# A change to a kernel

A Trainium2 kernel in raw Bass. Each change is traced through the code before it is run; then its result is given, and at the end why.

## The inputs

From the reference program:

~~~python
D_MODEL = 1024
BATCH = 1
SEQ = 512
DEPTH = 2
DEC_BATCH = 8
DEC_SEQ = 8
PAST_LEN = 4096
PAGE_SIZE = 128
POOL_WIDTH = D_MODEL // 2
POOL_WINDOWS = (2, 4, 8, 16)
POOL_GROUPS = len(POOL_WINDOWS)
POOL_GROUP_DIM = POOL_WIDTH // POOL_GROUPS
POOL_BUF = max(POOL_WINDOWS) - 1
RET_WIDTH = D_MODEL - POOL_WIDTH
RET_HEADS = 4
RET_HEAD_DIM = RET_WIDTH // RET_HEADS
RET_CHUNK = 128
ROPE_BASE = 10000.0
IN_WIDTH = POOL_WIDTH + 4 * RET_WIDTH
N_EXPERT_GROUPS = 4
EXPERTS_PER_GROUP = 4
N_EXPERTS = N_EXPERT_GROUPS * EXPERTS_PER_GROUP
EXPERT_TOP_K = 2
D_EXPERT = D_MODEL // 4
RMS_EPS = 1e-6
GN_EPS = 1e-5
kernel_name = "hybrid_pool_retention_hmoe_step"
_drawn_inputs = setup_inputs
def setup_inputs(seed: int = 0) -> dict:
    key = jax.random.key(seed)
    ks = jax.random.split(key, 20)
    f32 = jnp.float32
    nrm = lambda k, s, sc: jax.random.normal(k, s, f32) * sc
    return {
        "x_prompt": nrm(ks[0], (BATCH, SEQ, D_MODEL), 1.0),
        "x_sample": nrm(ks[1], (DEC_BATCH, DEC_SEQ, D_MODEL), 1.0),
        "cache_pool": nrm(ks[2], (DEPTH, DEC_BATCH, POOL_BUF, POOL_WIDTH), 1.0),
        "state_ret": nrm(ks[3], (DEPTH, DEC_BATCH, RET_HEADS, RET_HEAD_DIM, RET_HEAD_DIM), 0.5),
        "norm_mix": 1.0 + nrm(ks[4], (DEPTH, D_MODEL), 0.02),
        "w_in": nrm(ks[5], (DEPTH, D_MODEL, IN_WIDTH), D_MODEL ** -0.5),
        "w_pool": nrm(ks[6], (DEPTH, POOL_GROUPS, POOL_GROUP_DIM, POOL_GROUP_DIM), POOL_GROUP_DIM ** -0.5),
        "pool_scale": 1.0 + nrm(ks[7], (DEPTH, POOL_WIDTH), 0.1),
        "ret_gn": 1.0 + nrm(ks[8], (DEPTH, RET_WIDTH), 0.02),
        "w_out": nrm(ks[9], (DEPTH, D_MODEL, D_MODEL), D_MODEL ** -0.5),
        "norm_ffn": 1.0 + nrm(ks[10], (DEPTH, D_MODEL), 0.02),
        "w_router_group": nrm(ks[11], (DEPTH, D_MODEL, N_EXPERT_GROUPS), D_MODEL ** -0.5),
        "b_router_group": nrm(ks[12], (DEPTH, N_EXPERT_GROUPS), 0.01),
        "w_router_expert": nrm(ks[13], (DEPTH, D_MODEL, N_EXPERTS), D_MODEL ** -0.5),
        "b_router_expert": nrm(ks[14], (DEPTH, N_EXPERTS), 0.01),
        "w_gate": nrm(ks[15], (DEPTH, N_EXPERTS, D_MODEL, D_EXPERT), D_MODEL ** -0.5),
        "w_up": nrm(ks[16], (DEPTH, N_EXPERTS, D_MODEL, D_EXPERT), D_MODEL ** -0.5),
        "w_down": nrm(ks[17], (DEPTH, N_EXPERTS, D_EXPERT, D_MODEL), D_EXPERT ** -0.5),
        "norm_final": 1.0 + nrm(ks[18], (D_MODEL,), 0.02),
    }
def setup_inputs(seed=0):
    import zlib
    import numpy as np
    out = dict(_drawn_inputs(seed))
    spreads = {}
    factors = {'ret_gn': 3.214, 'b_router_group': 2.782, 'b_router_expert': 11.819, 'norm_final': 8.385}
    for name, (base, spread) in spreads.items():
        noise = np.random.default_rng([zlib.crc32(name.encode()), seed]).standard_normal(out[name].shape)
        drawn = base * np.exp(spread * noise) if base else spread * noise
        out[name] = __import__('jax').numpy.asarray(drawn.astype(out[name].dtype))
    for name, factor in factors.items():
        out[name] = (out[name] * factor).astype(out[name].dtype)
    return out
~~~

## The kernel

This version passes the check below. Parts that the changes do not touch are left out, as marked.

~~~python
from contextlib import ExitStack
import numpy as np
import concourse.bass as bass
from concourse import mybir
ALU = mybir.AluOpType
ACT = mybir.ActivationFunctionType
AX = mybir.AxisListType
F32 = mybir.dt.float32
F32R = mybir.dt.float32r
BF16 = mybir.dt.bfloat16
I32 = mybir.dt.int32
U32 = mybir.dt.uint32
P = 128
D = 1024
SEQ, DECB, DECS, PAST = 512, 8, 8, 4096
NL = 2
KC = D // P
NT = 5
LAST = NT - 1
NSAMP = DECB * DECS
TOK = NT * P
PW = 512
NH = 4
HALF = 64
BUF = 15
IN_W = 5 * PW
NE, NG, EPG = 16, 4, 4
F = 256
UW = 16 + SEQ + DECB * 24
WIN_STEPS, WOUT_STEPS = 5 * KC, 2 * KC
W_STEPS = WIN_STEPS + WOUT_STEPS
ZB = 6
RAW, SPL = 3, 4
LOOP0, LOOP1 = 4, 13
EPS_RMS, EPS_GN = 1e-6, 1e-5
OUT_OF_RANGE = 1000000.0
def constant_tables():
# ... lines 38 to 47 left out
    def decay(chunk):
        i, j = p[None, :], p[:, None]
        same = (i // chunk == j // chunk) & (i >= j)
        e = np.exp(np.maximum(i - j, 0).astype(f)[:, None, :] * log_g[None, :, None])
        return np.where(same[:, None, :], e, 0).astype(f) * scale
    def qdecay(chunk):
        row = np.exp(((p % chunk) + 1.0).astype(f)[None, :] * log_g[:, None])
        return np.broadcast_to(row[None], (P, NH, P))
    def kdecay(chunk):
        return np.exp((chunk - 1.0 - (p % chunk)).astype(f)[:, None] * log_g[None]) * scale
# ... lines 58 to 63 left out
    parts = {
# ... lines 65 to 75 left out
        * np.tile(valid, 2)[:, :, None],
        "valid": valid,
    }
    at, cols, n = {}, [], 0
# ... lines 80 to 87 left out
def build(nc, a, o):
    at, _, _, chunk_decay = constant_tables()
    ncst = max(v[1] for v in at.values())
    ctx = ExitStack()
    with ctx:
        top = [((nc.sbuf_base + 63) // 64) * 64]
        def place(nbytes):
            off = top[0]
            top[0] += (nbytes + 31) // 32 * 32
            assert top[0] <= nc.SBUF_PARTITION_SIZE_BYTES, top[0]
            return off
        def tile(name, shape, dt=F32, off=None):
            size = int(np.prod(shape[1:])) * (2 if dt == BF16 else 4)
            return nc.alloc_sbuf_tensor_at(name, shape, dt, offset=place(size) if off is None else off)
# ... lines 102 to 110 left out
        wrs = tile("wrs", [P, KC, 40], F32R)
# ... lines 112 to 118 left out
        wgu = [tile(f"wgu{s}", [P, KC, 2 * F], off=slot_at[s]) for s in range(3)]
        wdn = [tile(f"wdn{s}", [P, 2, D], off=slot_at[s] + 16 * 1024) for s in range(3)]
# ... lines 121 to 125 left out
        hT = tile("hT", [P, KC, TOK], F32R, off=region)
        lT = tile("lT", [P, KC, TOK], F32R, off=region + 20 * 1024)
# ... lines 128 to 149 left out
        back = [tile(f"back{i}", [P, D], off=shared + 4096 * i) for i in range(2 * NT)]
# ... lines 151 to 153 left out
        def twice(name, i, at1):
            return [tile(f"{name}0", [P, NH, P], off=r12 + 2048 * i), tile(f"{name}1", [P, NH, P], off=region + at1)]
        qT = twice("qT", 0, 8 * 1024)
        kT, qdT, scT, kd, on = (twice(name, 1 + i, 20 * 1024 + 2048 * i) for i, name in enumerate(("kT", "qdT", "scT", "kd", "on")))
        rt = [r12 + 8192]
        def route(name, shape, dt=F32):
            off = rt[0]
            rt[0] += (int(np.prod(shape[1:])) * (2 if dt == BF16 else 4) + 31) // 32 * 32
            assert rt[0] <= r12 + 12 * 1024
            return tile(name, shape, dt, off)
# ... lines 164 to 204 left out
        vb = [tile(f"vb{i}", [P, DECB, P], off=(wa, e0 + 20 * 1024)[i]) for i in range(2)]
        ps = [ctx.enter_context(nc.psum_tensor(f"ps{i}", [P, 512], F32)) for i in range(8)]
        xn_d = nc.dram_tensor("xn_d", (TOK, D), F32).ap()
        y_d = nc.dram_tensor("y_d", (2 * TOK, D), F32).ap()
        def sem(name):
            return ctx.enter_context(nc.semaphore(name))
        ident_ld = sem("ident_ld"); cst_ld = sem("cst_ld"); x_ld = [sem(f"x_ld{t}") for t in range(NT)]; gain_ld = sem("gain_ld")
        small_ld = sem("small_ld"); raw_ld = [sem(f"raw_ld{i}") for i in range(RAW)]
        s0_ld = [sem(f"s0_ld{h}") for h in range(NH)]; gu_ld = [sem(f"gu_ld{i}") for i in range(3)]
        dn_ld = [sem(f"dn_ld{i}") for i in range(3)]; gat = [sem(f"gat{i}") for i in range(3)]
        comb_ld = [sem(f"comb_ld{t}") for t in range(NT)]
        xn_st = [sem(f"xn_st{t}") for t in range(NT)]; upool_st = sem("upool_st"); st_st = sem("st_st")
        s0_st = [sem(f"s0_st{h}") for h in range(NH)]; y_sc = [sem(f"y_sc{i}") for i in range(3)]
        out_st = sem("out_st")
        ready0 = sem("ready0"); sq_done = sem("sq_done"); rms_done = sem("rms_done"); xn_done = sem("xn_done")
        tr_done = sem("tr_done"); hi_done = sem("hi_done"); lo_done = sem("lo_done")
        whi = sem("whi"); wlo = sem("wlo"); wpe = sem("wpe"); zmm = sem("zmm")
# ... lines 222 to 229 left out
        wr_lo = sem("wr_lo"); lg_mm = sem("lg_mm"); gdone = sem("gdone"); gexp = sem("gexp")
# ... lines 231 to 241 left out
        def c(name, *shape):
            v = cst[:, at[name][0]:at[name][1]]
            if len(shape) == 1:
                return v.rearrange("p (a b) -> p a b", a=shape[0])
            if len(shape) == 2:
                return v.rearrange("p (a b c) -> p a b c", a=shape[0], b=shape[1])
            return v
        ident = c("ident")
        OFFS = {"q": 0, "k": 1, "v": 2, "g": 3}
        def zq(t, name):
            return z[:, t, OFFS[name], :]
        def heads(ap):
            return ap.rearrange("p (h d) -> p h d", h=NH)
        def over(ap, n, dim=1):
            v = ap.unsqueeze(dim)
            shape = list(v.shape)
            shape[dim] = n
            return v.to_broadcast(shape)
        ZUSES = [len(range(b, 5 * NT, ZB)) for b in range(ZB)]
        EUSES = [len(range(s, NE, 3)) for s in range(3)]
        def z_there(eng, L, g, t):
            m = 5 * g + t
            eng.wait_ge(zfree[m % ZB], L * ZUSES[m % ZB] + m // ZB + 1)
        def used(L, s, n):
            return n + (L * EUSES[s] + 1)
        def pair(ap, k):
            return ap[:, 2 * k:2 * k + 2, :].rearrange("p a b -> p (a b)")
        def experts(eng, body):
            def at(e):
                body(e, e % 3, tuple((e + d) // 3 for d in (-1, 0, 1)))
            for e in range(LOOP0):
                at(e)
            with eng.Fori(0, (LOOP1 - LOOP0) // 3) as i:
                for j in range(3):
                    body(i * 3 + (LOOP0 + j), (LOOP0 + j) % 3, tuple(i + (LOOP0 + j + d) // 3 for d in (-1, 0, 1)))
            for e in range(LOOP1, NE):
                at(e)
        def first(e):
            return isinstance(e, int) and e == 0
        def final(e):
            return isinstance(e, int) and e == NE - 1
        B_ON, B_Q, B_O, B_KV, B_OT, B_K, B_SC, B_BACK = 0, 1, (2, 3), 4, (5, 7), 6, 7, 3
        B_SKV = ((4, 2), (1, 6))
        B_W = (1, 2, 4, 5, 6, 7, 0, 3, 1, 2)
        def tr_bank(n, i):
            return ps[(4 if n % 2 else 5) + i % 3][:, :]
        def step_done(eng, S):
            L, s = divmod(S, W_STEPS)
            g, k = divmod(s, KC)
            if k < KC - 1:
                eng.wait_ge(wpe, (W_STEPS * L // KC + g) * (KC - 1) + k + 1)
            elif g < 5:
                eng.wait_ge(zmm, 5 * NT * L + NT * (g + 1))
            else:
                eng.wait_ge(xmm, 2 * NT * L + NT * (g - 4))
        block = ctx.enter_context(nc.Block())
        @block.sync
        def _(sp):
            def load_x(t):
                if t < LAST:
                    sp.dma_start(x[:, t, :], a["x_prompt"][0, t * P:(t + 1) * P, :]).then_inc(x_ld[t], 16)
                else:
                    sp.dma_start(x[0:NSAMP, LAST, :], a["x_sample"].rearrange("b s d -> (b s) d")).then_inc(x_ld[LAST], 16)
            def load_gain(n):
                if n:
                    sp.wait_ge(xn_done, 5 * n)
                src = a["norm_final"] if n == 2 * NL else a[("norm_mix", "norm_ffn")[n % 2]][n // 2]
                sp.dma_start(gain[:, :], src.partition_broadcast(P)).then_inc(gain_ld, 16)
            def load_raw(L, s):
                S = W_STEPS * L + s
                if S >= RAW:
                    sp.wait_ge(wlo, S - RAW + 1)
                if s < RAW and L:
                    sp.wait_ge(dpe, 2 * (NE * L - 1))
                if s < WIN_STEPS:
                    g, k = divmod(s, KC)
                    src = a["w_in"][L, k * P:(k + 1) * P, g * PW:(g + 1) * PW]
                else:
                    n, k = divmod(s - WIN_STEPS, KC)
                    src = a["w_out"][L, k * P:(k + 1) * P, n * PW:(n + 1) * PW]
                sp.dma_start(raw[S % RAW][:, :], src).then_inc(raw_ld[S % RAW], 16)
            def load_gu(L, e, s, wait=True):
                if wait:
                    sp.wait_ge(gpe, e * 4 + 4 * (NE * L - 2))
                sp.dma_start(wgu[s][:, :, 0:F], a["w_gate"][L, e].rearrange("(k p) f -> p k f", p=P)).then_inc(gu_ld[s], 16)
                sp.dma_start(wgu[s][:, :, F:2 * F], a["w_up"][L, e].rearrange("(k p) f -> p k f", p=P)).then_inc(gu_ld[s], 16)
            def load_dn(L, e, s, wait=True):
                if wait and not (isinstance(e, int) and NE * L + e == 2):
                    sp.wait_ge(dpe, e * 2 + 2 * (NE * L - 2))
                sp.dma_start(wdn[s][:, :, :], a["w_down"][L, e].rearrange("(k p) d -> p k d", p=P)).then_inc(dn_ld[s], 16)
            def overflow(L):
                v = ov[L]
                sp.wait_ge(most_done, L + 1)
                n = sp.value_load(most[0:1, 0:1], min_val=0, max_val=2 * TOK)
                with sp.If(n > P):
                    sp.wait_ge(dpe, 2 * NE * (L + 1))
                    sp.sem_inc(v["d"], 1)
                    with sp.Fori(1, NT) as turn:
                        with sp.Fori(0, NE) as e:
                            sp.wait_ge(v["d"], turn * NE + e - NE + 1)
                            sp.dma_start(wgu[0][:, :, 0:F], a["w_gate"][L, e].rearrange("(k p) f -> p k f", p=P)).then_inc(v["ld"], 16)
                            sp.dma_start(wgu[0][:, :, F:2 * F], a["w_up"][L, e].rearrange("(k p) f -> p k f", p=P)).then_inc(v["ld"], 16)
                            sp.dma_start(wdn[0][:, :, :], a["w_down"][L, e].rearrange("(k p) d -> p k d", p=P)).then_inc(v["ld"], 16)
                    sp.wait_ge(v["sc"], 16 * (NT - 1) * NE)
                with sp.Else():
                    sp.wait_ge(most_done, L + 1)
            def small_tables(L):
# ... lines 349 to 359 left out
                sp.dma_start(o["new_pool_sample"][L, :, 0:BUF - DECS, :], a["cache_pool"][L, :, DECS:BUF, :]).then_inc(out_st, 16)
            sp.dma_start(cst[:, 0:P], a["cst"][:, 0:P]).then_inc(ident_ld, 16)
            load_x(0)
            load_gain(0)
# ... lines 364 to 369 left out
            for L in range(NL):
                for s in range(RAW, WIN_STEPS):
# ... lines 372 to 376 left out
                    if s == 20:
                        for t in (3, LAST):
                            z_there(sp, L, 0, t)
                        sp.dma_start(o["new_pool_prompt"][L, 0], unat[P - BUF:P, 3, :]).then_inc(upool_st, 16)
                        sp.dma_start(o["new_pool_sample"][L, :, BUF - DECS:BUF, :], unat[0:NSAMP, LAST, :]).then_inc(upool_st, 16)
                for s in range(WIN_STEPS, W_STEPS):
                    load_raw(L, s)
# ... lines 384 to 405 left out
                overflow(L)
                for s in range(3):
                    sp.wait_ge(y_sc[s], 16 * EUSES[s] * (L + 1))
                for i in range(2 * NT):
                    t, k = divmod(i, 2)
                    n = P if t < LAST else NSAMP
                    sp.dma_start(back[i][0:n, :], y_d[k * TOK + t * P:k * TOK + t * P + n, :]).then_inc(comb_ld[t], 16)
            sp.wait_ge(out_st, 16 * NL)
            sp.wait_ge(upool_st, 32 * NL)
            sp.wait_ge(st_st, 16 * NL)
            for h in range(NH):
                sp.wait_ge(s0_st[h], 16 * NL)
        @block.gpsimd
        def _(pool):
            chain = [0]
            def link(ins):
                chain[0] += 1
                ins.then_inc(pool_chain, 1)
                pool.wait_ge(pool_chain, chain[0])
            pool.memset(eps[:, 0:1], EPS_RMS).then_inc(ready0, 1)
            pool.memset(eps[:, 1:2], EPS_GN).then_inc(ready0, 1)
            pool.memset(uT[:, :], 0.0).then_inc(ready0, 1)
            pool.memset(dT[:, SEQ + NSAMP:TOK], 0.0).then_inc(ready0, 1)
            pool.wait_ge(cst_ld, 32)
            def rope_tile(L, t):
                for qk in (0, 1):
# ... lines 432 to 443 left out
            def load_s0(L, h):
                pool.dma_start(s0[h][:, :, :], a["state_ret"][L, :, h].rearrange("b d e -> d b e")).then_inc(s0_ld[h], 16)
            def gate_gain(L, t):
                z_there(pool, L, 4, t)
                pool.tensor_tensor(z[:, t, 3, :], z[:, t, 3, :], gnrow[:, :], ALU.mult).then_inc(sg_done, 1)
            def gather(e):
                s = e % 3
                pool.indirect_dma_start(out=hg[s][:, :], out_offset=None, in_=xn_d,
                                        in_offset=bass.IndirectOffsetOnAxis(ap=tidx[:, e:e + 1], axis=0),
                                        bounds_check=TOK - 1, oob_is_err=False).then_inc(gat[s], 16)
            def scatter(L, e):
                s = e % 3
                pool.wait_ge(yA, NE * L + e + 1)
                pool.wait_ge(yV, NE * L + e + 1)
                pool.indirect_dma_start(out=y_d, out_offset=bass.IndirectOffsetOnAxis(ap=pidx[:, e:e + 1], axis=0),
                                        in_=y[s][:, :], in_offset=None,
                                        bounds_check=2 * TOK - 1, oob_is_err=False).then_inc(y_sc[s], 16)
            for L in range(NL):
# ... lines 462 to 522 left out
                with pool.If(n > P):
# ... lines 524 to 526 left out
                    with pool.Fori(1, NT) as turn:
                        with pool.Fori(0, NE) as e:
# ... lines 529 to 531 left out
                            pool.indirect_dma_start(out=hg[0][:, :], out_offset=None, in_=xn_d,
                                                    in_offset=bass.IndirectOffsetOnAxis(ap=gidx[:, 0:1], axis=0),
                                                    bounds_check=TOK - 1, oob_is_err=False).then_inc(v["g"], 16)
                            pool.wait_ge(v["y"], col - NE + 1)
                            pool.tensor_copy(sidx[:, :], pidx[:, bass.ds(col, 1)])
                            pool.drain()
                            pool.indirect_dma_start(out=y_d, out_offset=bass.IndirectOffsetOnAxis(ap=sidx[:, 0:1], axis=0),
                                                    in_=y[0][:, :], in_offset=None,
                                                    bounds_check=2 * TOK - 1, oob_is_err=False).then_inc(v["sc"], 16)
                            pool.wait_ge(v["sc"], 16 * (col - NE + 1))
                with pool.Else():
                    pool.wait_ge(t_mm, NE * (L + 1))
                pool.wait_ge(t_mm, NE * (L + 1))
        def o_hi(eng, L, t):
            eng.wait_ge(on_tr, NT * L + t + 1)
            eng.activation(hT[:, NH:KC, t * P:(t + 1) * P], heads(ps[B_ON][:, :]), ACT.Copy).then_inc(ohi, 1)
        @block.scalar
        def _(sc):
            chain = [0]
            def norm_root(n, t):
                if n == 0:
                    sc.wait_ge(x_ld[t], 16)
                    sc.wait_ge(ready0, 5)
                elif n % 2:
                    sc.wait_ge(xw, 10 * (n // 2) + NT + t + 1)
                    if t >= 3:
                        sc.wait_ge(s0_st[t - 3], 8 * (n + 1))
                else:
                    sc.wait_ge(comb, 10 * (n // 2 - 1) + 2 * (t + 1))
                sc.activation(xn[n % 2][t][:, :], x[:, t, :], ACT.Square, accum_out=ss[:, t:t + 1]).then_inc(sq_done, 1)
                sc.wait_ge(sq_done, NT * n + t + 1)
                sc.activation(rms[:, t:t + 1], ss[:, t:t + 1], ACT.Sqrt, bias=eps[:, 0:1], scale=1.0 / D).then_inc(rms_done, 1)
            def norm_hi(n, t):
                if n % 2:
                    sc.wait_ge(xn_done, NT * n + t + 1)
                    sc.dma_start(xn_d[t * P:(t + 1) * P, :], xn[1][t][:, :]).then_inc(xn_st[t], 16)
                    if t == 0:
                        for h in range(2, NH):
                            sc.wait_ge(s0_st[h], 8 * (n + 1))
                for half in range(2):
                    i = 2 * t + half
                    sc.wait_ge(tr_done, 10 * n + i + 1)
                    sc.activation(hT[:, 4 * half:4 * half + 4, t * P:(t + 1) * P], tr_bank(n, i).rearrange("p (k c) -> p k c", k=4),
                                  ACT.Copy).then_inc(hi_done, 1)
            def norm(n):
                norm_root(n, 0)
                for t in range(NT):
                    if t + 1 < NT:
                        norm_root(n, t + 1)
                    if n == 0 and t == 1:
                        for s in range(RAW):
                            w_hi(0, s)
                    norm_hi(n, t)
            def w_hi(L, s):
                S = W_STEPS * L + s
                sc.wait_ge(raw_ld[S % RAW], 16 * (S // RAW + 1))
                if S >= SPL:
                    step_done(sc, S - SPL)
                sc.activation(wh[S % SPL][:, :], raw[S % RAW][:, :], ACT.Copy).then_inc(whi, 1)
            def z_evac(L, g, tiles):
                for t in tiles:
                    m = 5 * g + t
                    sc.wait_ge(zmm, 25 * L + m + 1)
                    dst = unat[:, t, :] if g == 0 else z[:, t, g - 1, :]
                    sc.activation(dst, ps[m % ZB][:, :], ACT.Silu if g == 4 else ACT.Copy).then_inc(zfree[m % ZB], 1)
            def gu_hi(L, e, s, n):
                X = NE * L + e
                sc.wait_ge(gu_ld[s], used(L, s, n) * 32)
                for p in range(4):
                    if not first(e):
                        sc.wait_ge(gpe, X * 4 + (p - 3))
                    sc.activation(eh[p][:, :], pair(wgu[s], p), ACT.Copy).then_inc(ghi, 1)
            def dn_hi(L, e, s, n):
                X = NE * L + e
                sc.wait_ge(dn_ld[s], used(L, s, n) * 16)
                for k in range(2):
                    if not first(e):
                        sc.wait_ge(dpe, X * 2 + (k - 1))
                    sc.activation(eh[4 + k][:, :], wdn[s][:, k, :], ACT.Copy).then_inc(dhi, 1)
            def rows_hi(L, e):
                for half in range(2):
                    sc.wait_ge(t_mm, NE * L + e + 1)
                    sc.activation(hgTh[:, 4 * half:4 * half + 4, :], ps[1 + half][:, :].rearrange("p (k c) -> p k c", k=4), ACT.Copy).then_inc(hg_hi, 1)
            def y_evac(L, e, s, n):
                sc.wait_ge(dpe, (NE * L + e) * 2 + 2)
                if L or not (isinstance(n, int) and n == 0):
                    sc.wait_ge(y_sc[s], (used(L, s, n) - 1) * 16)
                sc.activation(y[s][:, 0:512], ps[3][:, :], ACT.Copy).then_inc(yA, 1)
            def expert(L, e, s, n):
                X = NE * L + e
                if not first(e):
                    dn_hi(L, e - 1, (s + 2) % 3, n[0])
                if not final(e):
                    gu_hi(L, e + 1, (s + 1) % 3, n[2])
                sc.wait_ge(gpe, X * 4 + 4)
                sc.activation(act[:, :], ps[0][:, 0:F], ACT.Silu).then_inc(silu_done, 1)
                if not final(e):
# ... lines 629 to 633 left out
            def pool_u(L, g):
                if g or L:
                    sc.wait_ge(d_done, NH * L + g)
                sc.wait_ge(ut_done, NH * L + g + 1)
                samp = uT[:, 16 + SEQ:].rearrange("p (b w) -> p b w", b=DECB)
                sc.activation(uT[:, 16:16 + SEQ], ps[6][:, :], ACT.Copy).then_inc(uT_done, 1)
                sc.activation(samp[:, :, 16:24], ps[7][:, 0:NSAMP].rearrange("p (b s) -> p b s", b=DECB), ACT.Copy).then_inc(uT_done, 1)
                sc.activation(samp[:, :, 1:16], ps[7][:, P:P + DECB * BUF].rearrange("p (b s) -> p b s", b=DECB), ACT.Copy).then_inc(uT_done, 1)
            def pool_hi(L, g):
                sc.wait_ge(small_ld, 128 * (L + 1))
                sc.wait_ge(yp_done, NH * L + g + 1)
                sc.activation(hP[:, g, 0:SEQ], ps[6][:, :], ACT.Copy, scale=pscale[:, g:g + 1]).then_inc(phi, 1)
                sc.activation(hP[:, g, SEQ:TOK], ps[7][:, 0:P], ACT.Copy, scale=pscale[:, g:g + 1]).then_inc(phi, 1)
            def qk_evac(L, t):
                if t == 0:
                    sc.wait_ge(upool_st, 32 * (L + 1))
                sc.wait_ge(qk_tr, NT * L + t + 1)
                sc.activation(qT[t % 2][:, :, :], heads(ps[B_Q][:, :]), ACT.Copy).then_inc(qk_ev, 1)
                sc.activation(kT[t % 2][:, :, :], heads(ps[B_K][:, :]), ACT.Copy).then_inc(qk_ev, 1)
            def key_decay(L, t):
                sc.wait_ge(rope, NT * L + t + 1)
                if t >= 2:
                    sc.wait_ge(kv_mm, LAST * L + t - 1)
                for h in range(NH):
                    last = sc.activation(kd[t % 2][:, h, :], zq(t, "k")[:, h * P:(h + 1) * P], ACT.Copy,
                                         scale=c("kdec", 2)[:, int(t == LAST), h:h + 1])
                last.then_inc(kd_done, 1)
            for L in range(NL):
# ... lines 662 to 664 left out
                norm(2 * L)
                for s in range(RAW, WIN_STEPS + SPL):
                    w_hi(L, s)
                    g, k = divmod(s, KC)
                    if k == 5 and g:
                        pool_u(L, g - 1)
                    if k == 2 and g:
                        if g >= 2:
                            pool_hi(L, g - 2)
                        if g == 5:
                            qk_evac(L, 0)
                        z_evac(L, g - 1, (0, 2, 4) if g < 5 else range(NT))
                sc.wait_ge(cst_ld, 32)
                key_decay(L, 0)
                for t in range(NT):
# ... lines 680 to 697 left out
                norm(2 * L + 1)
                sc.wait_ge(lgT_mm, 2 * L + 1)
                sc.activation(lgT[0:40, 0:TOK // 2], ps[7][0:40, 0:TOK // 2], ACT.Copy).then_inc(lgT_ev, 1)
                sc.wait_ge(gdone, L + 1)
                sc.activation(gex[:, :, :], gd[:, :, :], ACT.Exp).then_inc(gexp, 1)
# ... lines 703 to 740 left out
        def pool_mix(pe, L, g):
            pe.wait_ge(d_done, NH * L + g + 1)
            pe.matmul(ps[6][:, :], wpool[:, g, :], dT[:, 0:SEQ], start=True, stop=True)
            pe.matmul(ps[7][:, 0:P], wpool[:, g, :], dT[:, SEQ:TOK], start=True, stop=True).then_inc(yp_done, 1)
        def on_t(pe, L, t):
            pe.wait_ge(on_done, NT * L + t + 1)
            if t:
                pe.wait_ge(olo, NT * L + t)
            for h in range(NH):
                last = pe.transpose(ps[B_ON][:, h * P:(h + 1) * P], on[t % 2][:, h, :], ident)
            last.then_inc(on_tr, 1)
        @block.tensor
        def _(pe):
            def transposes(n, t):
                pe.wait_ge(ident_ld, 16)
                pe.wait_ge(xn_done, NT * n + t + 1)
                for half in range(2):
                    i = 2 * t + half
                    if i >= 3:
                        pe.wait_ge(lo_done, 10 * n + i - 2)
                    for k in range(4):
                        last = pe.transpose(tr_bank(n, i)[:, k * P:(k + 1) * P], xn[n % 2][t][:, (4 * half + k) * P:(4 * half + k + 1) * P], ident)
                    last.then_inc(tr_done, 1)
            def three(out, hi_l, lo_l, hi_r, lo_r, first, final):
                pe.matmul(out, hi_l, hi_r, start=first, stop=False)
                pe.matmul(out, hi_l, lo_r, start=False, stop=False)
                return pe.matmul(out, lo_l, hi_r, start=False, stop=final)
            def rows_t(s):
                for k in range(KC):
                    last = pe.transpose(ps[1 + k // 4][:, (k % 4) * P:(k % 4 + 1) * P], hg[s][:, k * P:(k + 1) * P], ident)
                return last
            def act_t():
                for k in range(2):
                    last = pe.transpose(ps[5][:, k * P:(k + 1) * P], act[:, k * P:(k + 1) * P], ident)
                return last
            def expert(L, e, s, n):
                X = NE * L + e
# ... lines 778 to 795 left out
            def down(L, e, s):
                X = NE * L + e
# ... lines 798 to 801 left out
                for k in range(2):
                    pe.wait_ge(dlo, X * 2 + (k + 1))
                    for m in range(2):
                        cols = slice(m * 512, (m + 1) * 512)
                        last = three(ps[3 + m][:, :], actTh[:, k, :], actTl[:, k, :], eh[4 + k][:, cols],
                                     dnl[s][:, k, cols], k == 0, k == 1)
                    last.then_inc(dpe, 1)
            def win_mm(L, s, t):
                g, k = divmod(s, KC)
                S, m = W_STEPS * L + s, 5 * g + t
                pe.wait_ge(wlo, S + 1)
                if k == 0 and m >= ZB:
                    z_there(pe, L, (m - ZB) // 5, (m - ZB) % 5)
                last = three(ps[m % ZB][:, :], hT[:, k, t * P:(t + 1) * P], lT[:, k, t * P:(t + 1) * P],
                             wh[S % SPL][:, :], wl[S % SPL][:, :], k == 0, k == KC - 1)
                if k == KC - 1:
                    last.then_inc(zmm, 1)
                elif t == LAST:
                    last.then_inc(wpe, 1)
            def wout_mm(L, s, t):
                n, k = divmod(s, KC)
                S, m = W_STEPS * L + WIN_STEPS + s, 5 * n + t
                pe.wait_ge(wlo, S + 1)
                if k == 0 and m >= 8:
                    pe.wait_ge(xw, 10 * L + m - 7)
                h, l = (hP, lP) if k < NH else (hT, lT)
                last = three(ps[B_W[m]][:, :], h[:, k, t * P:(t + 1) * P], l[:, k, t * P:(t + 1) * P],
                             wh[S % SPL][:, :], wl[S % SPL][:, :], k == 0, k == KC - 1)
                if k == KC - 1:
                    last.then_inc(xmm, 1)
                elif t == LAST:
                    last.then_inc(wpe, 1)
            def qk_t(L, t):
                T = NT * L + t
                pe.wait_ge(rope, T + 1)
                if t:
                    pe.wait_ge(qk_ev, 2 * T)
                    pe.wait_ge(qd_done, T)
                for h in range(NH):
                    pe.transpose(ps[B_Q][:, h * P:(h + 1) * P], zq(t, "q")[:, h * P:(h + 1) * P], ident)
                for h in range(NH):
                    last = pe.transpose(ps[B_K][:, h * P:(h + 1) * P], zq(t, "k")[:, h * P:(h + 1) * P], ident)
                last.then_inc(qk_tr, 1)
            def back(L, i):
                pe.wait_ge(o_ev, 2 * L + i + 1)
                for h in (2 * i, 2 * i + 1):
                    last = pe.transpose(ps[B_BACK][:, h * P:(h + 1) * P], scT[1][:, h, :], ident)
                if i:
                    last.then_inc(o_back, 1)
            for L in range(NL):
                transposes(2 * L, 0)
                for t in range(NT):
                    if t + 1 < NT:
                        transposes(2 * L, t + 1)
                    pe.wait_ge(lo_done, 10 * 2 * L + 2 * (t + 1))
                    for s in range(RAW):
                        win_mm(L, s, t)
                for s in range(RAW, WIN_STEPS):
# ... lines 860 to 862 left out
                    if g and k == 1:
                        if g == 1:
                            for t in range(NT):
                                z_there(pe, L, 0, t)
                            pe.wait_ge(small_ld, 128 * (L + 1))
                            pe.wait_ge(cst_ld, 32)
                        else:
                            pe.wait_ge(plo, 8 * L + 2 * (g - 1))
# ... lines 871 to 880 left out
                for t in range(NT):
                    T = NT * L + t
# ... lines 883 to 946 left out
                    for t in range(NT):
                        wout_mm(L, s, t)
                for t in range(NT + 2):
                    if t < NT:
                        for s in range(2 * KC - SPL, 2 * KC):
                            wout_mm(L, s, t)
                    if t >= 2:
                        transposes(2 * L + 1, t - 2)
                pe.wait_ge(lo_done, 10 * (2 * L + 2))
                pe.wait_ge(wr_lo, L + 1)
                for i in range(2):
                    cols = slice(i * TOK // 2, (i + 1) * TOK // 2)
                    out = ps[(7, 0)[i]]
                    for k in range(KC):
                        if k:
                            pe.matmul(out[0:20, 0:TOK // 2], wrs[:, k, 0:20], lT[:, k, cols], start=False, stop=False)
                        last = pe.matmul(out[0:40, 0:TOK // 2], wrs[:, k, :], hT[:, k, cols], start=(k == 0), stop=(k == KC - 1))
                        if k == 0:
                            pe.matmul(out[0:20, 0:TOK // 2], wrs[:, k, 0:20], lT[:, k, cols], start=False, stop=False)
                    last.then_inc(lgT_mm, 1)
                pe.wait_ge(lgT_ev, 2 * (L + 1))
                for t in range(NT):
                    last = pe.transpose(ps[3][:, 40 * t:40 * t + 40], lgT[0:40, t * P:(t + 1) * P], ident[0:40, 0:40])
                last.then_inc(lg_mm, 1)
                pe.wait_ge(taken_done, L + 1)
                for t in range(NT):
# ... lines 973 to 981 left out
                last.then_inc(tab_mm, 1)
                pe.wait_ge(gat[0], 16 * used(L, 0, 0))
                rows_t(0).then_inc(t_mm, 1)
                experts(pe, lambda e, s, n: expert(L, e, s, n))
# ... lines 986 to 1011 left out
        def o_lo(ve, L, t):
            ve.wait_ge(ohi, NT * L + t + 1)
            dst = (slice(None), slice(NH, KC), slice(t * P, (t + 1) * P))
            ve.tensor_tensor(lT[dst], heads(ps[B_ON][:, :]), hT[dst].bitcast(F32), ALU.subtract).then_inc(olo, 1)
        def x_add(ve, L, n, t):
            m = 5 * n + t
            ve.wait_ge(xmm, 10 * L + m + 1)
            v = x[:, t, n * 512:(n + 1) * 512]
            ve.tensor_tensor(v, v, ps[B_W[m]][:, :], ALU.add).then_inc(xw, 1)
        def routing(ve, L, link, gu_lo):
            def col(i):
                return small[:, i, :]
            def wide(ap, n):
                return ap.unsqueeze(2).to_broadcast([P, NT, n])
            def first_of(vals, best, hot):
                link(ve.tensor_tensor(key[:, :, :], vals, wide(best, 4), ALU.is_ge))
                link(ve.tensor_tensor(key[:, :, :], key[:, :, :], c("rank4", NT), ALU.mult))
                link(ve.tensor_reduce(col(9), key[:, :, :], AX.X, ALU.max))
                link(ve.tensor_tensor(hot, key[:, :, :], wide(col(9), 4), ALU.is_equal))
# ... lines 1031 to 1037 left out
            G = lg[:, :, 0:4]
# ... lines 1039 to 1074 left out
            ve.tensor_tensor(atslot[:, :, :], over(c("before"), 2 * NT), in_turn[:, :].unsqueeze(2).to_broadcast([P, 2 * NT, P]), ALU.is_equal)
# ... lines 1076 to 1093 left out
        def _(ve):
            chain = [0]
            def link(ins):
                chain[0] += 1
                ins.then_inc(dve_chain, 1)
                ve.wait_ge(dve_chain, chain[0])
            def norm_lo(n, t):
                for half in range(2):
                    i = 2 * t + half
                    ve.wait_ge(hi_done, 10 * n + i + 1)
                    dst = (slice(None), slice(4 * half, 4 * half + 4), slice(t * P, (t + 1) * P))
                    ve.tensor_tensor(lT[dst], tr_bank(n, i).rearrange("p (k c) -> p k c", k=4), hT[dst].bitcast(F32),
                                     ALU.subtract).then_inc(lo_done, 1)
            def norm(n, add=None):
                if add:
                    add(0)
                ve.wait_ge(gain_ld, 16 * (n + 1))
                for t in range(NT):
                    if add and t + 1 < NT:
                        add(t + 1)
                    ve.wait_ge(rms_done, NT * n + t + 1)
                    link(ve.reciprocal(rstd[:, t:t + 1], rms[:, t:t + 1]))
                    ve.scalar_tensor_tensor(out=xn[n % 2][t][:, :], in0=x[:, t, :], scalar=rstd[:, t:t + 1], in1=gain[:, :],
                                            op0=ALU.mult, op1=ALU.mult).then_inc(xn_done, 1)
                    if n == 0 and t == 1:
                        for s in range(RAW):
                            w_lo(0, s)
                    if t and n < 2 * NL:
                        norm_lo(n, t - 1)
                if n < 2 * NL:
                    norm_lo(n, LAST)
            def w_lo(L, s):
                S = W_STEPS * L + s
                ve.wait_ge(whi, S + 1)
                ve.tensor_tensor(wl[S % SPL][:, :], raw[S % RAW][:, :], wh[S % SPL][:, :].bitcast(F32), ALU.subtract).then_inc(wlo, 1)
            def gu_lo(L, e, s):
                for p in range(4):
                    ve.wait_ge(ghi, (NE * L + e) * 4 + (p + 1))
                    ve.tensor_tensor(pair(gul[s], p), pair(wgu[s], p), eh[p][:, :].bitcast(F32), ALU.subtract).then_inc(glo, 1)
            def dn_lo(L, e, s):
                for k in range(2):
                    ve.wait_ge(dhi, (NE * L + e) * 2 + (k + 1))
                    ve.tensor_tensor(dnl[s][:, k, :], wdn[s][:, k, :], eh[4 + k][:, :].bitcast(F32), ALU.subtract).then_inc(dlo, 1)
            def rows_lo(L, e):
                for half in range(2):
                    ve.wait_ge(hg_hi, (NE * L + e) * 2 + (half + 1))
                    ks = slice(4 * half, 4 * half + 4)
                    ve.tensor_tensor(hgTl[:, ks, :], ps[1 + half][:, :].rearrange("p (k c) -> p k c", k=4), hgTh[:, ks, :].bitcast(F32),
                                     ALU.subtract).then_inc(hg_lo, 1)
            def y_evac(L, e, s, n):
                ve.wait_ge(dpe, (NE * L + e) * 2 + 2)
                if L or not (isinstance(n, int) and n == 0):
                    ve.wait_ge(y_sc[s], (used(L, s, n) - 1) * 16)
                ve.tensor_copy(y[s][:, 512:D], ps[4][:, :]).then_inc(yV, 1)
            def expert(L, e, s, n):
                X = NE * L + e
# ... lines 1150 to 1160 left out
                ve.tensor_tensor(actTl[:, :, :], ps[5][:, 0:F].rearrange("p (k c) -> p k c", k=2), actTh[:, :, :].bitcast(F32),
                                 ALU.subtract).then_inc(at_lo, 1)
            ve.memset(x[NSAMP:P, LAST, :], 0.0).then_inc(ready0, 1)
            def pool_d(L, g):
                ve.wait_ge(win_done, 10 * L + (g + 1) * (g + 2) // 2)
# ... lines 1166 to 1177 left out
            def pool_lo(L, g):
                ve.wait_ge(phi, 8 * L + 2 * g + 1)
                ve.scalar_tensor_tensor(out=lP[:, g, 0:SEQ], in0=ps[6][:, :], scalar=pscale[:, g:g + 1], in1=hP[:, g, 0:SEQ].bitcast(F32),
                                        op0=ALU.mult, op1=ALU.subtract).then_inc(plo, 1)
                ve.wait_ge(phi, 8 * L + 2 * g + 2)
                ve.scalar_tensor_tensor(out=lP[:, g, SEQ:TOK], in0=ps[7][:, 0:P], scalar=pscale[:, g:g + 1], in1=hP[:, g, SEQ:TOK].bitcast(F32),
                                        op0=ALU.mult, op1=ALU.subtract).then_inc(plo, 1)
            def combine(L, t):
                for k in range(2):
                    i = 2 * t + k
                    n = P if t < LAST else NSAMP
                    if k == 0:
                        ve.wait_ge(comb_ld[t], 32 * (L + 1))
                    if k:
                        ve.wait_ge(comb, 10 * L + 2 * t + 1)
                    ve.scalar_tensor_tensor(out=x[0:n, t, :], in0=back[i][0:n, :], scalar=pgate[0:n, k, t:t + 1], in1=x[0:n, t, :],
                                            op0=ALU.mult, op1=ALU.add).then_inc(comb, 1)
            def q_decay(L, t):
                T = NT * L + t
                ve.wait_ge(qk_ev, 2 * T + 1)
                ve.tensor_tensor(qdT[t % 2][:, :, :], heads(ps[B_Q][:, :]), c("qdec", 2, NH)[:, int(t == LAST), :, :], ALU.mult).then_inc(qd_done, 1)
            def o_bank(t):
                return ps[B_O[t % 2] if t < LAST else B_BACK]
            def group_stats(L, t):
                if t < LAST:
                    ve.wait_ge(o_mm, (NT + 1) * L + t + 1)
                for h in range(NH):
                    last = ve.bn_stats(bnst[:, h, :], o_bank(t)[:, h * P:(h + 1) * P])
                link(last)
                for h in range(NH):
                    last = ve.bn_aggr(mv[:, h, :], bnst[:, h, :])
                last.then_inc(gn_st, 1)
            def group_norm(L, t):
                T = NT * L + t
                ve.wait_ge(gn_rt, T + 1)
                link(ve.reciprocal(gnrs[:, :], gnrt[:, :]))
                if t >= 2:
                    ve.wait_ge(on_tr, T - 1)
                for h in range(NH):
                    last = ve.tensor_scalar(on[t % 2][:, h, :], o_bank(t)[:, h * P:(h + 1) * P], mv[:, h, 0:1], gnrs[:, h:h + 1], ALU.subtract, ALU.mult)
                last.then_inc(gn_free, 1)
                ve.wait_ge(gn_free, T + 1)
                ve.wait_ge(sg_done, T + 1)
                ve.tensor_tensor(on[t % 2][:, :, :], on[t % 2][:, :, :], heads(zq(t, "g")), ALU.mult).then_inc(on_done, 1)
            ve.wait_ge(ready0, 5)
            for L in range(NL):
# ... lines 1224 to 1227 left out
                else:
                    norm(0)
                    ve.wait_ge(cst_ld, 32)
                for s in range(RAW, WIN_STEPS + SPL):
                    w_lo(L, s)
                    g, k = divmod(s, KC)
                    if k == 2 and g >= 2:
                        pool_lo(L, g - 2)
                    if s == WIN_STEPS + 2:
                        ve.wait_ge(upool_st, 32 * (L + 1))
                        q_decay(L, 0)
                    if k == 2 and 0 < g < 5:
                        for t in (1, 3):
# ... lines 1241 to 1246 left out
                for t in range(NT):
                    T = NT * L + t
# ... lines 1249 to 1306 left out
_INS = ["x_prompt", "x_sample", "cache_pool", "state_ret", "norm_mix", "w_in", "w_pool", "pool_scale", "ret_gn", "w_out",
        "norm_ffn", "w_router_group", "b_router_group", "w_router_expert", "b_router_expert", "w_gate", "w_up", "w_down",
        "norm_final"]
_OUTS = [("y_prompt", (1, SEQ, D)), ("y_sample", (DECB, DECS, D)), ("new_pool_prompt", (NL, 1, BUF, PW)),
         ("new_ret_prompt", (NL, 1, NH, P, P)), ("new_pool_sample", (NL, DECB, BUF, PW)), ("new_ret_sample", (NL, DECB, NH, P, P))]
def kernel(**inputs):
# ... lines 1313 to 1317 left out
    _, cst, tri, _ = constant_tables()
    host = {k: np.ascontiguousarray(inputs[k]) for k in _INS}
    host.update(cst=cst, tri=tri.astype(ml_dtypes.bfloat16))
    for k, v in host.items():
        arrays[f"in_{k}"] = v
        aps[k] = nc.dram_tensor(f"in_{k}", v.shape, mybir.dt.from_np(v.dtype), kind="ExternalInput").ap()
    outs = {k: nc.dram_tensor(f"out_{k}", s, F32, kind="ExternalOutput").ap() for k, s in _OUTS}
# ... lines 1325 to 1328 left out
~~~

## The check

Each version is built for the chip and then run in the instruction-level simulator with its race detector on. The run must end, and the outputs must be finite and agree with the reference within bounds. A version can fail by a data race, a semaphore race, a deadlock, NaN or inf, wrong values, a read of memory that it has not written, or a refusal by the build. The simulator fills memory that was never written with NaN and refuses most reads of bytes that still belong to an earlier tile.

## Change 1, to the kernel above

~~~diff
--- before.py
+++ after.py
@@ -208,11 +208,10 @@
         y_d = nc.dram_tensor("y_d", (2 * TOK, D), F32).ap()
         def sem(name):
             return ctx.enter_context(nc.semaphore(name))
-        ident_ld = sem("ident_ld"); cst_ld = sem("cst_ld"); x_ld = [sem(f"x_ld{t}") for t in range(NT)]; gain_ld = sem("gain_ld")
+        ident_ld = sem("ident_ld"); cst_ld = sem("cst_ld"); row_ld = [sem(f"row_ld{t}") for t in range(NT)]; gain_ld = sem("gain_ld")
         small_ld = sem("small_ld"); raw_ld = [sem(f"raw_ld{i}") for i in range(RAW)]
-        s0_ld = [sem(f"s0_ld{h}") for h in range(NH)]; gu_ld = [sem(f"gu_ld{i}") for i in range(3)]
-        dn_ld = [sem(f"dn_ld{i}") for i in range(3)]; gat = [sem(f"gat{i}") for i in range(3)]
-        comb_ld = [sem(f"comb_ld{t}") for t in range(NT)]
+        s0_ld = [sem(f"s0_ld{h}") for h in range(NH)]; gu_ld = [[sem(f"gu_ld{s}_{h}") for h in range(2)] for s in range(3)]
+        dn_ld = [[sem(f"dn_ld{s}_{k}") for k in range(2)] for s in range(3)]; gat = [sem(f"gat{i}") for i in range(3)]
         xn_st = [sem(f"xn_st{t}") for t in range(NT)]; upool_st = sem("upool_st"); st_st = sem("st_st")
         s0_st = [sem(f"s0_st{h}") for h in range(NH)]; y_sc = [sem(f"y_sc{i}") for i in range(3)]
         out_st = sem("out_st")
@@ -299,9 +298,9 @@
         def _(sp):
             def load_x(t):
                 if t < LAST:
-                    sp.dma_start(x[:, t, :], a["x_prompt"][0, t * P:(t + 1) * P, :]).then_inc(x_ld[t], 16)
+                    sp.dma_start(x[:, t, :], a["x_prompt"][0, t * P:(t + 1) * P, :]).then_inc(row_ld[t], 16)
                 else:
-                    sp.dma_start(x[0:NSAMP, LAST, :], a["x_sample"].rearrange("b s d -> (b s) d")).then_inc(x_ld[LAST], 16)
+                    sp.dma_start(x[0:NSAMP, LAST, :], a["x_sample"].rearrange("b s d -> (b s) d")).then_inc(row_ld[LAST], 16)
             def load_gain(n):
                 if n:
                     sp.wait_ge(xn_done, 5 * n)
@@ -321,14 +320,17 @@
                     src = a["w_out"][L, k * P:(k + 1) * P, n * PW:(n + 1) * PW]
                 sp.dma_start(raw[S % RAW][:, :], src).then_inc(raw_ld[S % RAW], 16)
             def load_gu(L, e, s, wait=True):
-                if wait:
-                    sp.wait_ge(gpe, e * 4 + 4 * (NE * L - 2))
-                sp.dma_start(wgu[s][:, :, 0:F], a["w_gate"][L, e].rearrange("(k p) f -> p k f", p=P)).then_inc(gu_ld[s], 16)
-                sp.dma_start(wgu[s][:, :, F:2 * F], a["w_up"][L, e].rearrange("(k p) f -> p k f", p=P)).then_inc(gu_ld[s], 16)
+                for h in range(2):
+                    if wait:
+                        sp.wait_ge(gpe, e * 4 + 4 * (NE * L - 3) + 2 * h + 2)
+                    ks, rows = slice(4 * h, 4 * h + 4), slice(4 * h * P, (4 * h + 4) * P)
+                    sp.dma_start(wgu[s][:, ks, 0:F], a["w_gate"][L, e, rows].rearrange("(k p) f -> p k f", p=P)).then_inc(gu_ld[s][h], 16)
+                    sp.dma_start(wgu[s][:, ks, F:2 * F], a["w_up"][L, e, rows].rearrange("(k p) f -> p k f", p=P)).then_inc(gu_ld[s][h], 16)
             def load_dn(L, e, s, wait=True):
-                if wait and not (isinstance(e, int) and NE * L + e == 2):
-                    sp.wait_ge(dpe, e * 2 + 2 * (NE * L - 2))
-                sp.dma_start(wdn[s][:, :, :], a["w_down"][L, e].rearrange("(k p) d -> p k d", p=P)).then_inc(dn_ld[s], 16)
+                for k in range(2):
+                    if wait and not (isinstance(e, int) and NE * L + e == 2):
+                        sp.wait_ge(dpe, e * 2 + 2 * (NE * L - 3) + k + 1)
+                    sp.dma_start(wdn[s][:, k, :], a["w_down"][L, e, k * P:(k + 1) * P]).then_inc(dn_ld[s][k], 16)
             def overflow(L):
                 v = ov[L]
                 sp.wait_ge(most_done, L + 1)
@@ -409,7 +411,7 @@
                 for i in range(2 * NT):
                     t, k = divmod(i, 2)
                     n = P if t < LAST else NSAMP
-                    sp.dma_start(back[i][0:n, :], y_d[k * TOK + t * P:k * TOK + t * P + n, :]).then_inc(comb_ld[t], 16)
+                    sp.dma_start(back[i][0:n, :], y_d[k * TOK + t * P:k * TOK + t * P + n, :]).then_inc(row_ld[t], 16)
             sp.wait_ge(out_st, 16 * NL)
             sp.wait_ge(upool_st, 32 * NL)
             sp.wait_ge(st_st, 16 * NL)
@@ -550,7 +552,7 @@
             chain = [0]
             def norm_root(n, t):
                 if n == 0:
-                    sc.wait_ge(x_ld[t], 16)
+                    sc.wait_ge(row_ld[t], 16)
                     sc.wait_ge(ready0, 5)
                 elif n % 2:
                     sc.wait_ge(xw, 10 * (n // 2) + NT + t + 1)
@@ -596,15 +598,16 @@
                     sc.activation(dst, ps[m % ZB][:, :], ACT.Silu if g == 4 else ACT.Copy).then_inc(zfree[m % ZB], 1)
             def gu_hi(L, e, s, n):
                 X = NE * L + e
-                sc.wait_ge(gu_ld[s], used(L, s, n) * 32)
                 for p in range(4):
+                    if p % 2 == 0:
+                        sc.wait_ge(gu_ld[s][p // 2], used(L, s, n) * 32)
                     if not first(e):
                         sc.wait_ge(gpe, X * 4 + (p - 3))
                     sc.activation(eh[p][:, :], pair(wgu[s], p), ACT.Copy).then_inc(ghi, 1)
             def dn_hi(L, e, s, n):
                 X = NE * L + e
-                sc.wait_ge(dn_ld[s], used(L, s, n) * 16)
                 for k in range(2):
+                    sc.wait_ge(dn_ld[s][k], used(L, s, n) * 16)
                     if not first(e):
                         sc.wait_ge(dpe, X * 2 + (k - 1))
                     sc.activation(eh[4 + k][:, :], wdn[s][:, k, :], ACT.Copy).then_inc(dhi, 1)
@@ -668,9 +671,9 @@
                     g, k = divmod(s, KC)
                     if k == 5 and g:
                         pool_u(L, g - 1)
+                    if k == 1 and g >= 2:
+                        pool_hi(L, g - 2)
                     if k == 2 and g:
-                        if g >= 2:
-                            pool_hi(L, g - 2)
                         if g == 5:
                             qk_evac(L, 0)
                         z_evac(L, g - 1, (0, 2, 4) if g < 5 else range(NT))
@@ -831,6 +834,18 @@
                     last.then_inc(xmm, 1)
                 elif t == LAST:
                     last.then_inc(wpe, 1)
+            def logits(L, i):
+                pe.wait_ge(wr_lo, L + 1)
+                pe.wait_ge(lo_done, 10 * (2 * L + 1) + (6, 10)[i])
+                cols = slice(i * TOK // 2, (i + 1) * TOK // 2)
+                out = ps[(7, 0)[i]]
+                for k in range(KC):
+                    if k:
+                        pe.matmul(out[0:20, 0:TOK // 2], wrs[:, k, 0:20], lT[:, k, cols], start=False, stop=False)
+                    last = pe.matmul(out[0:40, 0:TOK // 2], wrs[:, k, :], hT[:, k, cols], start=(k == 0), stop=(k == KC - 1))
+                    if k == 0:
+                        pe.matmul(out[0:20, 0:TOK // 2], wrs[:, k, 0:20], lT[:, k, cols], start=False, stop=False)
+                last.then_inc(lgT_mm, 1)
             def qk_t(L, t):
                 T = NT * L + t
                 pe.wait_ge(rope, T + 1)
@@ -950,20 +965,11 @@
                     if t < NT:
                         for s in range(2 * KC - SPL, 2 * KC):
                             wout_mm(L, s, t)
+                    if t == NT + 1:
+                        logits(L, 0)
                     if t >= 2:
                         transposes(2 * L + 1, t - 2)
-                pe.wait_ge(lo_done, 10 * (2 * L + 2))
-                pe.wait_ge(wr_lo, L + 1)
-                for i in range(2):
-                    cols = slice(i * TOK // 2, (i + 1) * TOK // 2)
-                    out = ps[(7, 0)[i]]
-                    for k in range(KC):
-                        if k:
-                            pe.matmul(out[0:20, 0:TOK // 2], wrs[:, k, 0:20], lT[:, k, cols], start=False, stop=False)
-                        last = pe.matmul(out[0:40, 0:TOK // 2], wrs[:, k, :], hT[:, k, cols], start=(k == 0), stop=(k == KC - 1))
-                        if k == 0:
-                            pe.matmul(out[0:20, 0:TOK // 2], wrs[:, k, 0:20], lT[:, k, cols], start=False, stop=False)
-                    last.then_inc(lgT_mm, 1)
+                logits(L, 1)
                 pe.wait_ge(lgT_ev, 2 * (L + 1))
                 for t in range(NT):
                     last = pe.transpose(ps[3][:, 40 * t:40 * t + 40], lgT[0:40, t * P:(t + 1) * P], ident[0:40, 0:40])
@@ -1115,11 +1121,11 @@
                     link(ve.reciprocal(rstd[:, t:t + 1], rms[:, t:t + 1]))
                     ve.scalar_tensor_tensor(out=xn[n % 2][t][:, :], in0=x[:, t, :], scalar=rstd[:, t:t + 1], in1=gain[:, :],
                                             op0=ALU.mult, op1=ALU.mult).then_inc(xn_done, 1)
+                    if t and n < 2 * NL:
+                        norm_lo(n, t - 1)
                     if n == 0 and t == 1:
                         for s in range(RAW):
                             w_lo(0, s)
-                    if t and n < 2 * NL:
-                        norm_lo(n, t - 1)
                 if n < 2 * NL:
                     norm_lo(n, LAST)
             def w_lo(L, s):
@@ -1187,7 +1193,7 @@
                     i = 2 * t + k
                     n = P if t < LAST else NSAMP
                     if k == 0:
-                        ve.wait_ge(comb_ld[t], 32 * (L + 1))
+                        ve.wait_ge(row_ld[t], 16 + 32 * (L + 1))
                     if k:
                         ve.wait_ge(comb, 10 * L + 2 * t + 1)
                     ve.scalar_tensor_tensor(out=x[0:n, t, :], in0=back[i][0:n, :], scalar=pgate[0:n, k, t:t + 1], in1=x[0:n, t, :],
@@ -1231,7 +1237,7 @@
                 for s in range(RAW, WIN_STEPS + SPL):
                     w_lo(L, s)
                     g, k = divmod(s, KC)
-                    if k == 2 and g >= 2:
+                    if k == 1 and g >= 2:
                         pool_lo(L, g - 2)
                     if s == WIN_STEPS + 2:
                         ve.wait_ge(upool_st, 32 * (L + 1))
~~~

### Trace

1. Hunks in order.
 - `x_ld` and `comb_ld` merge into `row_ld[t]`; `gu_ld` becomes [slot][half] and `dn_ld` becomes [slot][k].
 - `load_x` increments `row_ld`.
 - `load_gu` makes four DMAs with two `gpe` waits; `load_dn` makes two DMAs with two `dpe` waits.
 - The `back` loads increment `row_ld`.
 - `norm_root` waits on `row_ld`; `gu_hi` and `dn_hi` wait per half and per k.
 - Scalar `pool_hi` moves from k==2 to k==1.
 - New PE function `logits`; half 0 is issued before `transposes(2L+1, 4)` (banks 7 and 0).
 - VE `norm_lo(n, t-1)` goes before the early `w_lo` calls; the `combine` wait becomes 16 + 32(L+1); VE `pool_lo` moves to k==1.

2. Semaphore count. Removed: `x_ld` 5, `comb_ld` 5, `gu_ld` 3, `dn_ld` 3, total 16. Added: `row_ld` 5, `gu_ld` 6, `dn_ld` 6, total 17. The net is one more. The Trainium skill gives 256 per NeuronCore. The kernel's total cannot be formed, since declarations are left out, so a small risk stays.

3. `row_ld[t]`. The x load brings 16, and the two back loads of layer 0 bring 48, of layer 1 bring 80. The waits are 16, 16+32=48, 16+64=80. Can a back load meet the wait for 16? SP issues back loads after `sp.wait_ge(y_sc[s], ...)`, which follows scatters of expert results. Those depend on scalar having done `norm_root(0, t)` for every t. The value 16 therefore comes from `load_x` alone. Each later wait needs every increment issued so far, so no partial mix of DMAs meets it. Layer 1's back loads are likewise far behind layer 0's `combine`. Closed.

4. `load_gu` release. With X = `NE * L + e`, expert e uses slot e%3, last held, for e of 3 or more, by X-3. h=0 waits for 4(X-3)+2, h=1 for 4(X-3)+4 = 4(X-2), the old value. X=3: 2 and 4. X=10: 30 and 32. X=31: 114 and 116. Is `gpe` per pair? Scalar's guard on `eh[p]` is `X * 4 + (p - 3)` = 4(X-1)+p+1, so pair p of an expert is increment p+1. Pairs 0 and 1 cover k 0..3 by `2 * k:2 * k + 2`, which is `ks` for h=0. Scalar reads those bytes into `eh[p]` and VE reads them into `gul[s]`; PE needs both products to finish the pair. PE's expert body is partly left out, but its increment for pair p stands for consumption of both hi and lo operands. Half 1 bytes are disjoint. No race found.

5. Could a wait value be negative? X=2, L=0, h=0 would give 8-12+2 = -2. The call sites of `load_gu` in SP are left out. The guard for X==2 exists in `load_dn` only, and the old `load_gu` would already have waited for 0 there, so whether X=2 takes `wait=True` is not shown. Left at that.

6. `load_gu` shapes. `rows` is 0:512, then 512:1024; the rearrange gives [128,4,256], and the destination `wgu[s][:, ks, 0:F]` is [128,4,256]. k = 4h+j on both sides matches. Two DMAs of 16 each go on `gu_ld[s][h]`, and scalar waits `used * 32` at p=0 for half 0 and p=2 for half 1. First use: 32; second: 64; L=1 first use of slot 0: (6+1)·32 = 224. VE reads follow `ghi`, so they inherit the wait. Could the next use's DMA fill a pending wait? It is issued only after PE finished the same half, hence after scalar's wait. Closed.

7. `load_dn`. k=0 waits 2(X-3)+1, k=1 waits 2(X-3)+2. `down` increments `dpe` once per k after reading `eh[4 + k]` and `dnl[s][:, k, cols]`. X=3: 1 and 2. The X==2 skip stays, with the slot fresh. Each semaphore gets 16 per use, and `used * 16` matches. The destination [128,1024] matches rows k*P. The second wait of each pair is the old value, so SP never waits for more than it did.

8. `pool_hi`/`pool_lo` at k==1. Could it deadlock? At g=2 scalar has issued `w_hi(17)` and VE `w_lo(17)`, then both attend to group 0: `yp_done` 1, then `phi`. PE at g=2, k==1 itself waits `plo` 8L+2, which needs `pool_lo(0)`; so `pool_mix(0)` stands earlier in PE order, needing weights up to step 17 at most, all released. The same holds for g=3 and g=4. For g=5 (s=41) PE needs only steps up to 39 in its loop. Scalar `pool_u(3)` is at s=37, before. The position of `pool_d` on VE is left out; it must precede `pool_lo` of its group. It could only hurt if it stood exactly at k==1 after it or in the k==2 step, which nothing printed suggests; a residual risk.

9. Banks 6 and 7 in this move: PE rewrites them after `plo`, which comes after both readers. VE still waits `phi` before reading the same bank, so scalar and VE do not overlap there. Counts of `phi` and `plo` keep their order. Clean.

10. VE `norm` reorder, n=0, t=1. `norm_lo(0, 0)` waits `hi_done` 1 and 2. Scalar gives them in `norm_hi(0, 0)` at its t=0, before its `w_hi(0, s)` calls. That needs `tr_done` 1 and 2 from `transposes(0, 0)`, which needs `xn_done` 1. No `wlo` is in that chain. Then `w_lo(0, s)` waits for `whi`, which scalar issues next with no wait on VE for S<4. PE's `transposes(0, 1)` needs `lo_done` 1, now earlier. Closed by that chain.

11. `logits(L, 0)`. Columns 0:320 cover tiles 0, 1 and half of 2. Tile 2's halves are i=4,5, so `lo_done` must be 10n+6; n=2L+1 gives exactly `10 * (2 * L + 1) + 6`. Half 1 waits 10n+10, the old value. `lo_done` follows `hi_done`, so both `hT` and `lT` are there.

12. Bank 7 against neighbours. Odd-n transposes use `4 + i % 3`, banks 4 to 6. `B_W[5]` is 7, read by VE's `x_add` for n=1, t=0; VE passes that before its `norm_lo` of tile 2. Bank 0 is `B_W[6]` for t=1, also passed. The start flag of `logits` clears bank 7 only, whose group is not interleaved within that bank. The scalar copy waits `lgT_mm` 2L+1. Closed.

13. Does PE block the chain for `lo_done` 6? At t==6 all `wout_mm` and `transposes` up to tile 3 are issued. VE reaches `norm_lo(n, 2)` in its t=3 turn after `add(4)`, which needs `xmm` 10L+10, issued at PE t=4. Scalar's `norm_hi(n, 2)` needs `tr_done` of tile 2. No step needs tile 4. The other wait, `wr_lo` L+1, used to come after all of `lo_done`. Its producer is left out; were it behind `norm(2L+1)` on VE, PE would stall before tile 4's transposes for ever. The router weights do not depend on the norm, so an earlier place is natural, but no printed line settles it.

14. Weighing. The printed lines show no fault: counts, shapes and bank users agree. The riskiest new access is half 0 of `wgu[s]` reloaded while half 1 is still in use, closed by the per-pair `gpe` count and `4 * (NE * L - 3) + 2 * h + 2`. Second is the early `wr_lo` wait, a possible deadlock on unseen lines; third the unseen place of `pool_d`. The forecast is a pass.

Verdict before the run: it passes the check (chance of passing: 84 in 100).

### Result

The version passed the check.

## Why change 1 passed

A near version failed with a semaphore race:

~~~text
SemaphoreRace: Activation (I-2051) waits for semaphore $116 gu_ld0 >= 32, which can be met by SP (I-337) (incremented it to 16), SP (I-338) (incremented it to 32) and also by SP (I-339) (incremented it to 48), SP (I-340) (incremented it to 64): on hardware the wait may pass after either.
~~~

From that version to this one (the hunks that bear on the fault; 4 others are left out):

~~~diff
--- before.py
+++ after.py
@@ -209,9 +209,8 @@
         def sem(name):
             return ctx.enter_context(nc.semaphore(name))
-        ident_ld = sem("ident_ld"); cst_ld = sem("cst_ld"); x_ld = [sem(f"x_ld{t}") for t in range(NT)]; gain_ld = sem("gain_ld")
+        ident_ld = sem("ident_ld"); cst_ld = sem("cst_ld"); row_ld = [sem(f"row_ld{t}") for t in range(NT)]; gain_ld = sem("gain_ld")
         small_ld = sem("small_ld"); raw_ld = [sem(f"raw_ld{i}") for i in range(RAW)]
-        s0_ld = [sem(f"s0_ld{h}") for h in range(NH)]; gu_ld = [sem(f"gu_ld{i}") for i in range(3)]
-        dn_ld = [sem(f"dn_ld{i}") for i in range(3)]; gat = [sem(f"gat{i}") for i in range(3)]
-        comb_ld = [sem(f"comb_ld{t}") for t in range(NT)]
+        s0_ld = [sem(f"s0_ld{h}") for h in range(NH)]; gu_ld = [[sem(f"gu_ld{s}_{h}") for h in range(2)] for s in range(3)]
+        dn_ld = [[sem(f"dn_ld{s}_{k}") for k in range(2)] for s in range(3)]; gat = [sem(f"gat{i}") for i in range(3)]
         xn_st = [sem(f"xn_st{t}") for t in range(NT)]; upool_st = sem("upool_st"); st_st = sem("st_st")
         s0_st = [sem(f"s0_st{h}") for h in range(NH)]; y_sc = [sem(f"y_sc{i}") for i in range(3)]
@@ -326,11 +325,11 @@
                         sp.wait_ge(gpe, e * 4 + 4 * (NE * L - 3) + 2 * h + 2)
                     ks, rows = slice(4 * h, 4 * h + 4), slice(4 * h * P, (4 * h + 4) * P)
-                    sp.dma_start(wgu[s][:, ks, 0:F], a["w_gate"][L, e, rows].rearrange("(k p) f -> p k f", p=P)).then_inc(gu_ld[s], 16)
-                    sp.dma_start(wgu[s][:, ks, F:2 * F], a["w_up"][L, e, rows].rearrange("(k p) f -> p k f", p=P)).then_inc(gu_ld[s], 16)
+                    sp.dma_start(wgu[s][:, ks, 0:F], a["w_gate"][L, e, rows].rearrange("(k p) f -> p k f", p=P)).then_inc(gu_ld[s][h], 16)
+                    sp.dma_start(wgu[s][:, ks, F:2 * F], a["w_up"][L, e, rows].rearrange("(k p) f -> p k f", p=P)).then_inc(gu_ld[s][h], 16)
             def load_dn(L, e, s, wait=True):
                 for k in range(2):
                     if wait and not (isinstance(e, int) and NE * L + e == 2):
                         sp.wait_ge(dpe, e * 2 + 2 * (NE * L - 3) + k + 1)
-                    sp.dma_start(wdn[s][:, k, :], a["w_down"][L, e, k * P:(k + 1) * P]).then_inc(dn_ld[s], 16)
+                    sp.dma_start(wdn[s][:, k, :], a["w_down"][L, e, k * P:(k + 1) * P]).then_inc(dn_ld[s][k], 16)
             def overflow(L):
                 v = ov[L]
@@ -602,5 +601,5 @@
                 for p in range(4):
                     if p % 2 == 0:
-                        sc.wait_ge(gu_ld[s], used(L, s, n) * 64 - 32 + 16 * p)
+                        sc.wait_ge(gu_ld[s][p // 2], used(L, s, n) * 32)
                     if not first(e):
                         sc.wait_ge(gpe, X * 4 + (p - 3))
@@ -609,5 +608,5 @@
                 X = NE * L + e
                 for k in range(2):
-                    sc.wait_ge(dn_ld[s], used(L, s, n) * 32 - 16 + 16 * k)
+                    sc.wait_ge(dn_ld[s][k], used(L, s, n) * 16)
                     if not first(e):
                         sc.wait_ge(dpe, X * 2 + (k - 1))
~~~

The place most easily broken is the half-by-half wait on weight loads. `load_gu` now issues four DMAs per expert, and scalar starts on half 0 before half 1 need have landed. The new version gives each half its own semaphore: `.then_inc(gu_ld[s][h], 16)` and `sc.wait_ge(gu_ld[s][p // 2], used(L, s, n) * 32)`. For the first use the wait is 32, and only the two DMAs of that half can supply it.

The near version put all four on `gu_ld[s]` and waited for `used(L, s, n) * 64 - 32 + 16 * p`, which is 32 at p=0 and 64 at p=2. Its message says that `gu_ld0 >= 32` can be met by I-337 and I-338, and also by I-339 and I-340; those are likely half 1. The wait at 64 needs all four, so only the partial one is ambiguous.

The deciding rule is the message's, and the Trainium skill's DMA page agrees: DMAs in flight on one semaphore can fill each other's counts, since up to 16 engines finish independently. `dn_ld` had the same form, 16 then 32 on one semaphore, and now has `dn_ld[s][k]`; that pair is not named by the message.

The next use of a half is issued only after PE is past that pair, hence after scalar's wait.

The trace in hindsight. The forecast was right. Step 6 decided it: two DMAs of 16 per `gu_ld[s][h]`, wait 32, then 64, and 224 for slot 0 in layer 1; all recount correctly. It asked only whether the slot's next use could fill the wait, and did not say that the other half of the same use would do so on a shared semaphore. Step 14 ranked the `gpe` release first instead.

Steps 2, 5, 8 and 13 left doubts on left-out lines: the semaphore total, the calls for X=2, the place of `pool_d`, and the producer of `wr_lo`. The pass settles them for the build and the simulator: no refusal and no deadlock arose. It settles nothing about the chip.

To carry over. When one load is split so that its consumer can start on the first part, check that every other DMA that increments the semaphore of that partial wait is ordered after the wait or after the increments it counts; without that order, a partial count on a shared semaphore does not identify which DMAs have landed.
